# A change to a kernel

A Trainium2 kernel in raw Bass. Each change is traced through the code before it is run; then its result is given, and at the end why.

## The inputs

From the reference program:

~~~python
D_MODEL = 1024
BATCH = 1
SEQ = 256
DEPTH = 2
PLE_DIM = 256
D_FF = 2816
SB_HEADS = 8
SB_HEAD_DIM = 64
DF_HEADS = 4
DF_QK_DIM = 64
DF_V_DIM = 2 * DF_QK_DIM
SB_W = SB_HEADS * SB_HEAD_DIM
DF_QK_W = DF_HEADS * 2 * DF_QK_DIM
DF_W = DF_HEADS * DF_V_DIM
IN_SPLITS = (SB_W, SB_W, SB_W, DF_QK_W, DF_QK_W, DF_W, D_MODEL, D_MODEL)
D_IN = SB_W * 3 + DF_QK_W * 2 + DF_W + 2 * D_MODEL
BLOCK_Q = 128
ROPE_THETA = 10000.0
NORM_EPS = 1e-6
SUBLN_EPS = 1e-5
kernel_name = "hybrid_stickbreak_diffattn_macaron_trunk"
_drawn_inputs = setup_inputs
def setup_inputs(seed: int = 0) -> dict:
    key = jax.random.key(seed)
    ks = jax.random.split(key, 24)
    f32 = jnp.float32
    def w(k, shape, fan_in):
        return jax.random.normal(k, shape, f32) * (fan_in ** -0.5)
    def gain(k, n):
        return 1.0 + 0.05 * jax.random.normal(k, (DEPTH, n), f32)
    offsets = jax.random.randint(ks[2], (BATCH, 1), 0, SEQ, dtype=jnp.int32)
    positions = (jnp.arange(SEQ, dtype=jnp.int32)[None, :] + offsets).astype(jnp.int32)
    return {
        "x": jax.random.normal(ks[0], (BATCH, SEQ, D_MODEL), f32),
        "p": jax.random.normal(ks[1], (DEPTH, BATCH, SEQ, PLE_DIM), f32),
        "positions": positions,
        "ffn1_pre_g": gain(ks[3], D_MODEL),
        "ffn1_w_gu": w(ks[4], (DEPTH, D_MODEL, 2 * D_FF), D_MODEL),
        "ffn1_w_down": w(ks[5], (DEPTH, D_FF, D_MODEL), D_FF),
        "ffn1_post_g": gain(ks[6], D_MODEL),
        "mix_pre_g": gain(ks[7], D_MODEL),
        "w_in": w(ks[8], (DEPTH, D_MODEL, D_IN), D_MODEL),
        "diff_lambda": 0.1 * jax.random.normal(ks[9], (DEPTH, 4, DF_QK_DIM), f32),
        "diff_subln_g": gain(ks[10], DF_V_DIM),
        "w_branch_sb": w(ks[11], (DEPTH, SB_W, D_MODEL), SB_W),
        "w_branch_diff": w(ks[12], (DEPTH, DF_W, D_MODEL), DF_W),
        "w_out": w(ks[13], (DEPTH, D_MODEL, D_MODEL), D_MODEL),
        "mix_post_g": gain(ks[14], D_MODEL),
        "ffn2_pre_g": gain(ks[15], D_MODEL),
        "ffn2_w_gu": w(ks[16], (DEPTH, D_MODEL, 2 * D_FF), D_MODEL),
        "ffn2_w_down": w(ks[17], (DEPTH, D_FF, D_MODEL), D_FF),
        "ffn2_post_g": gain(ks[18], D_MODEL),
        "ple_pre_g": gain(ks[19], D_MODEL),
        "w_ple_gate": w(ks[20], (DEPTH, D_MODEL, D_MODEL), D_MODEL),
        "w_ple_proj": w(ks[21], (DEPTH, PLE_DIM, D_MODEL), PLE_DIM),
        "ple_post_g": gain(ks[22], D_MODEL),
    }
def setup_inputs(seed=0):
    import zlib
    import numpy as np
    out = dict(_drawn_inputs(seed))
    spreads = {}
    factors = {'ffn2_post_g': 3.184, 'ple_pre_g': 4.167}
    for name, (base, spread) in spreads.items():
        noise = np.random.default_rng([zlib.crc32(name.encode()), seed]).standard_normal(out[name].shape)
        drawn = base * np.exp(spread * noise) if base else spread * noise
        out[name] = __import__('jax').numpy.asarray(drawn.astype(out[name].dtype))
    for name, factor in factors.items():
        out[name] = (out[name] * factor).astype(out[name].dtype)
    return out
~~~

## The kernel

This version passes the check below. Parts that the changes do not touch are left out, as marked.

~~~python
import math
from contextlib import ExitStack
import numpy as np
import concourse.bass as bass
from concourse import mybir
ALU = mybir.AluOpType
ACT = mybir.ActivationFunctionType
AX_X = mybir.AxisListType.X
F32 = mybir.dt.float32
F32R = mybir.dt.float32r
BF16 = mybir.dt.bfloat16
I32 = mybir.dt.int32
P = 128
DEPTH, SEQ, D = 2, 256, 1024
PLE, FF = 256, 2816
SB_HEADS, SB_D = 8, 64
DF_HEADS, DF_D = 4, 64
DF_V = 2 * DF_D
THETA, EPS, SUB_EPS = 10000.0, 1e-6, 1e-5
NEG = -1.0e30
TT = SEQ // P
KD = D // P
FC = 256
NC = FF // FC
W = 512
SLOTS = 3
UNIT = 2048
U_FFN = 3 * NC
U_FFN1 = 0
U_WIN = U_FFN1 + U_FFN
U_BSB = U_WIN + 20
U_BDF = U_BSB + 2
U_WOUT = U_BDF + 2
U_FFN2 = U_WOUT + 4
U_PROJ = U_FFN2 + U_FFN
U_GATE = U_PROJ + 1
UNITS = U_GATE + 4
# ... lines 38 to 45 left out
FACTOR = (0.5, 1.0, 0.5, 1.0)
LAM_INIT = [0.8 - 0.6 * math.exp(-0.3 * n) for n in range(DEPTH)]
# ... lines 48 to 51 left out
def trunk_kernel(nc, a, out):
    with ExitStack() as ctx:
        def sb(name, shape, dt=F32):
            return ctx.enter_context(nc.sbuf_tensor(name, shape, dt))
        def sem(name):
            return ctx.enter_context(nc.semaphore(name))
        ps = ctx.enter_context(nc.psum_tensor("ps", [P, 8, W], F32))
        def bank(b):
            return ps[:, b, :]
        def pair(b):
            return ps[:, b:b + 2, :].rearrange("p b n -> p (b n)")
# ... lines 63 to 73 left out
        p_nat = sb("p_nat", [P, TT, PLE])
        tmp = sb("tmp", [P, TT, D])
# ... lines 76 to 88 stand in the diff
        r_pre = sb("r_pre", [P, TT])
        r_query = sb("r_query", [P, TT])
# ... lines 91 to 104 left out
        gates = sb("gates", [P, 2, TT, D])
# ... lines 106 to 131 left out
        turns = sb("turns", [P, TT, 32])
# ... lines 133 to 139 left out
        raw_in = [sem(f"raw_in{s}") for s in range(SLOTS)]
        hi_ready = sem("hi_ready")
        split_done = sem("split_done")
        units_used = sem("units_used")
        gu_done = sem("gu_done")
# ... lines 145 to 150 left out
        p_high = sem("p_high")
        p_split = sem("p_split")
# ... lines 153 to 159 stand in the diff
        pre_scale = sem("pre_scale")
        query_scale = sem("query_scale")
        squared_post = sem("squared_post")
# ... lines 163 to 165 left out
        win_done = sem("win_done")
# ... lines 167 to 194 left out
        d_square = sem("d_square")
# ... lines 196 to 209 left out
        layer_g = sem("layer_g")
# ... lines 211 to 213 left out
        lam_loaded = sem("lam_loaded")
# ... lines 215 to 219 left out
        d_lam = sem("d_lam")
        setup_step = sem("setup_step")
# ... lines 222 to 229 stand in the diff
        HT_BANK, P_BANK = 6, 7
        GU_BANK = (4, 5)
        WIN_BANK = ((4, 5), (2, 3))
        DOWN_PAIR = (0, 2)
        OUT_PAIR = (0, 6)
# ... lines 235 to 240 left out
        DF_BANK = (6, 7)
# ... lines 242 to 244 left out
        def wait_product(eng, done, count, i, u, t, c=0):
            if t == 0:
                eng.wait_ge(done, count)
            else:
                eng.wait_ge(units_used, UNITS * i + 3 * c + u + 1 + SLOTS)
        F_UNIT = (U_WIN - 1, U_FFN2 - 1, U_PROJ - 1, UNITS - 1)
# ... lines 251 to 256 stand in the diff
            sp_.dma_start(g_rows[64:66, :], a["diff_subln_g"]).then_inc(g_in, 16)
            def load(i, u, parts, c=0):
                sp_.wait_ge(split_done, UNITS * i + 3 * c + u + 1)
                for dst, src in parts:
                    sp_.dma_start(dst, src).then_inc(raw_in[slot(u)], 16)
# ... lines 262 to 277 left out
            with sp_.Fori(0, DEPTH) as i:
                load_ffn(i, U_FFN1, a["ffn1_w_gu"], a["ffn1_w_down"])
                for m in range(20):
                    dst = raw[:, slot(U_WIN + m), :].rearrange("p (k n) -> p k n", k=4)
                    r0, c0 = (m % 2) * 4 * P, (m // 2) * W
                    src = a["w_in"][bass.ds(i, 1), r0:r0 + 4 * P, c0:c0 + W].rearrange("o (k p) n -> p (o k) n", p=P)
# ... lines 284 to 301 left out
        def _(pool):
# ... lines 303 to 327 left out
            for c in (0, 256):
                pool.affine_select(out=mask_sb[:, c:c + P], in_=mask_sb[:, c:c + P], compare_op=ALU.is_gt,
                                   fill=NEG, base=0, pattern=[[1, P]], channel_multiplier=-1)
                last = pool.affine_select(out=mask_df[:, c:c + P], in_=mask_df[:, c:c + P],
# ... lines 332 to 348 left out
            def rope(i, k):
                for t in range(TT):
# ... lines 351 to 363 left out
                    pool.tensor_tensor(slab[:, t, :], slab_c[:, t, :], rope_b[:, t, :], ALU.add).then_inc(roped, 1)
            pool.wait_ge(rope_ready, 1)
            with pool.Fori(0, DEPTH) as i:
# ... lines 367 to 370 left out
                pool.tensor_tensor(r_query[:, :], r_pre[:, :], q_factor[:, :], ALU.mult).then_inc(query_scale, 1)
                rope(i, 0)
                rope(i, 1)
                for hd in range(DF_HEADS):
                    pool.wait_ge(d_square, 4 * i + hd + 1)
# ... lines 376 to 382 left out
        @block.scalar
        def _(act):
# ... lines 385 to 397 stand in the diff
                    if half == 0:
                        act.wait_ge(raw_in[s], 32 * (UNITS // 3) * i + 32 * c + 32 * (u // 3) + 32)
                        act.wait_ge(units_used, UNITS * i + 3 * c + u + 1)
                    pieces = 2 if ks == 4 and gain is not None else 1
                    n = UNIT // 2 // pieces
                    for k in range(pieces * half, pieces * half + pieces):
                        part = slice(k * n, (k + 1) * n)
                        if gain is None:
                            last = act.activation(w_hi[:, s, part], raw[:, s, part], ACT.Copy)
                        else:
                            g = gain + (k if ks > 1 else 0)
                            last = act.activation(w_hi[:, s, part], raw[:, s, part], ACT.Copy,
                                                  scale=g_layer[:, g:g + 1])
                    last.then_inc(hi_ready, 1)
            def high_inputs(i, q, t):
                for n in range(2):
                    idx = 2 * t + n
                    act.wait_ge(x_turned, 20 * i + 4 * q + idx + 1)
# ... lines 416 to 443 stand in the diff
                               ACT.Copy).then_inc(ht_high, 1)
            def high_last_ht(i, f, t):
# ... lines 446 to 449 left out
            def silu(i, f, step, u, t, c=0):
                wait_product(act, gu_done, 2 * NC * i + NC * f + step + 1, i, u, t, c)
# ... lines 452 to 458 stand in the diff
                act.wait_ge(pre_scale, 8 * i + 4 * f + 2)
                silu(i, f, 0, u0 + 1, 1)
                with act.Fori(1, NC - 1) as c:
                    high(i, u0 + 1, c=c)
                    high_ht(i, f, c - 1)
                    high(i, u0 + 2, g0, c=c)
# ... lines 465 to 481 left out
            def stick_softplus(i, m):
                hd = m - SB_Z0
                if 0 <= hd < SB_HEADS:
# ... lines 485 to 487 left out
                    act.activation(soft[:, hd % 2, :], soft[:, hd % 2, :], ACT.Exp, scale=-1.0).then_inc(s_exp, 1)
                    act.wait_ge(s_exp, SB_HEADS * i + hd + 1)
                    act.activation(soft[:, hd % 2, :], soft[:, hd % 2, :], ACT.Ln, bias=1.0).then_inc(s_log, 1)
            def diff_after(i, m):
                if m >= DF_Z0 and (m - DF_Z0) % 2 == 0 and (m - DF_Z0) // 2 < DF_HEADS:
                    hd = (m - DF_Z0) // 2
                    act.wait_ge(d_max, DF_HEADS * i + hd + 1)
                    for c in range(2):
                        for t, (lo, hi) in enumerate(((0, P), (P, 384))):
                            last = act.activation(prob[:, c, lo:hi], bank(DF_BANK[c])[:, lo:hi], ACT.Exp,
                                                  bias=neg_max[:, 2 * c + t:2 * c + t + 1],
                                                  accum_out=p_sum[:, 2 * c + t:2 * c + t + 1])
                    last.then_inc(d_exp, 1)
# ... lines 501 to 504 left out
            def diff_mid(i, m):
                if m >= DF_P0 and (m - DF_P0) % 2 == 0 and (m - DF_P0) // 2 < DF_HEADS:
                    hd = (m - DF_P0) // 2
# ... lines 508 to 513 stand in the diff
                    last.then_inc(d_square, 1)
            def keep(i, m):
# ... lines 516 to 520 left out
                for t in range(TT):
                    wait_product(act, win_done, 10 * i + j + 1, i, U_WIN + m, t)
                    src = bank(WIN_BANK[j % 2][t])
                    if j < 6:
# ... lines 525 to 527 left out
                        act.activation(slab[:, t, :], src, ACT.Copy, scale=r[:, t:t + 1]).then_inc(kept_act, 1)
                    else:
                        g, n = (j - 6) // 2, (j - 6) % 2
                        act.activation(gates[:, g, t, n * W:(n + 1) * W], src, ACT.Copy,
# ... lines 532 to 544 stand in the diff
                            for t in range(TT):
                                act.activation(gates[:, g, t, :], gates[:, g, t, :], ACT.Sigmoid).then_inc(gate_sig, 1)
# ... lines 547 to 566 left out
                high_inputs(i, 2, 1)
                high(i, U_WIN + 26)
                high(i, U_WIN + 27)
                high(i, U_FFN2, 16)
            def load_post(i, name, n, s):
                act.wait_ge(h_ready, 16 * i + 4 * n + 4)
# ... lines 573 to 612 stand in the diff
            dve.memset(freq[:, 1:2], float(np.float32(THETA ** (-1 / 32)))).then_inc(h_ready, 4)
            for j in range(2, 32):
                last = dve.memset(freq[:, j:j + 1], float(np.float32(THETA ** (-j / 32))))
            linked = [0]
            def link(ins):
                linked[0] += 1
                ins.then_inc(setup_step, 1)
# ... lines 620 to 631 stand in the diff
                last = dve.tensor_scalar(ang[:, t, :], freq[:, :], pos_f[:, t:t + 1], None, ALU.mult)
            link(last)
            link(dve.tensor_scalar(turns[:, :, :], ang[:, :, :], 1 / (2 * math.pi), ROUND, ALU.mult, ALU.add))
            link(dve.tensor_scalar(turns[:, :, :], turns[:, :, :], -ROUND, None, ALU.add))
            for part in TWO_PI:
                link(dve.scalar_tensor_tensor(out=ang[:, :, :], in0=turns[:, :, :], scalar=-part, in1=ang[:, :, :],
                                              op0=ALU.mult, op1=ALU.add))
            link(dve.tensor_scalar(ang[:, :, :], ang[:, :, :], PI_IN, -PI_IN, ALU.min, ALU.max))
# ... lines 640 to 656 stand in the diff
                for half in halves:
                    dve.wait_ge(hi_ready, 2 * UNITS * i + 6 * c + 2 * u + half + 1)
                    pieces = 2 if ks == 4 and gain is not None else 1
                    n = UNIT // 2 // pieces
                    for k in range(pieces * half, pieces * half + pieces):
                        part = slice(k * n, (k + 1) * n)
                        if gain is None:
                            last = dve.tensor_tensor(w_lo[:, s, part], raw[:, s, part], whi[:, part], ALU.subtract)
                        else:
                            g = gain + (k if ks > 1 else 0)
                            last = dve.scalar_tensor_tensor(out=w_lo[:, s, part], in0=raw[:, s, part],
                                                            scalar=g_layer[:, g:g + 1], in1=whi[:, part],
# ... lines 669 to 676 stand in the diff
                    dve.tensor_tensor(x_lo[part], bank(X_BANK[q][idx]).rearrange("p (k n) -> p k n", k=4),
                                      x_hi[part].bitcast(F32), ALU.subtract).then_inc(x_split, 1)
            def low_ht(i, f, c):
                dve.wait_ge(ht_high, 2 * HTS * i + HTS * f + c + 1)
                dve.tensor_tensor(ht_lo[:, :, :], bank(HT_BANK).rearrange("p (k n) -> p k n", k=2),
                                  ht_hi[:, :, :].bitcast(F32), ALU.subtract).then_inc(ht_split, 1)
            def low_last_ht(i, f, t):
                toks = slice(t * P, (t + 1) * P)
                dve.wait_ge(ht_high, 2 * HTS * i + HTS * f + NC + t)
                dve.tensor_tensor(x_lo[:, 0:2, toks], bank(HT_BANK).rearrange("p (k n) -> p k n", k=2)[:, :, toks],
                                  x_hi[:, 0:2, toks].bitcast(F32), ALU.subtract).then_inc(ht_split, 1)
            def product(i, f, c, t):
                dve.wait_ge(silu_done, 4 * NC * i + 2 * NC * f + 2 * c + t + 1)
                dve.scalar_tensor_tensor(out=glu[:, t, 1, :], in0=bank(GU_BANK[t])[:, FC:2 * FC],
# ... lines 691 to 697 stand in the diff
                with dve.Fori(1, NC - 1) as c:
                    low(i, u0 + 1, c=c)
                    low_ht(i, f, c - 1)
                    low(i, u0 + 2, g0, c=c)
# ... lines 702 to 713 left out
            def gained(i, n, src, t, k):
                dve.tensor_tensor(tmp[:, t, HALVES[k]], src[:, HALVES[k]], post_g[:, n % 2, HALVES[k]],
                                  ALU.mult).then_inc(scaled, 1)
            def wait_gained(i, n, t):
                dve.wait_ge(post_in[n % 2], 32 * i + 16 * (n // 2) + 16)
                if n < 3:
                    dve.wait_ge(squared_post, 8 * i + 2 * n + t + 1)
                else:
                    dve.wait_ge(ple_e, 2 * i + t + 1)
            def update_h(i, n, t, k):
                if k == 0:
                    dve.wait_ge(post_scale, 8 * i + 2 * n + t + 1)
                dve.wait_ge(scaled, 16 * i + 4 * n + 2 * t + k + 1)
# ... lines 727 to 746 stand in the diff
                    s = slice(n * W, (n + 1) * W)
                    dve.tensor_tensor(gates[:, 1, t, s], bank(Y_DF_PAIR[t] + n), gates[:, 1, t, s],
                                      ALU.mult).then_inc(gated_df, 1)
                for n in range(2):
# ... lines 751 to 753 left out
                    dve.tensor_tensor(gates[:, 0, t, s], gates[:, 0, t, s], gates[:, 1, t, s],
                                      ALU.add).then_inc(merged, 1)
            def mixer(i):
                for m in range(23):
# ... lines 758 to 763 left out
                    if m >= DF_P0 and (m - DF_P0) % 2 == 0 and (m - DF_P0) // 2 < DF_HEADS:
                        hd = (m - DF_P0) // 2
                        dve.wait_ge(d_scale, DF_HEADS * i + hd + 1)
                        for t in range(TT):
                            last = dve.tensor_scalar(o_df[:, t, hd * DF_V:(hd + 1) * DF_V],
# ... lines 769 to 780 stand in the diff
                            wait_product(dve, win_done, 10 * i + j + 1, i, U_WIN + m, t)
                            dve.tensor_scalar((v_sb, v_df)[j == DFV][:, t, :], bank(WIN_BANK[j % 2][t]),
                                              r_pre[:, t:t + 1], None, ALU.mult).then_inc(kept_dve, 1)
                    diff = m >= DF_Z0 and (m - DF_Z0) % 2 == 0 and (m - DF_Z0) // 2 < DF_HEADS
                    if diff:
                        hd = (m - DF_Z0) // 2
                        dve.wait_ge(d_score, DF_HEADS * i + hd + 1)
                        for c in range(2):
                            for t, (lo, hi) in enumerate(((0, P), (P, 384))):
                                last = dve.tensor_reduce(neg_max[:, 2 * c + t:2 * c + t + 1],
                                                         bank(DF_BANK[c])[:, lo:hi], AX_X, ALU.max, negate=True)
                        last.then_inc(d_max, 1)
                    if m in (9, 11):
                        k = (m - 9) // 2
                        dve.wait_ge(qk_turned, 4 * i + 2 + k + 1)
                        dve.tensor_copy((dfq_t, dfk_t)[k][:, :, :].rearrange("p k n -> p (k n)"),
                                        pair(QK_PAIR)).then_inc(df_turned, 1)
                    hd = m - SB_Z0
                    if 0 <= hd < SB_HEADS:
                        dve.wait_ge(s_log, SB_HEADS * i + hd + 1)
                        dve.scalar_tensor_tensor(out=sp[:, hd % 2, :], in0=bank(SB_BANK[hd % 2])[:, 0:384], scalar=0.0,
                                                 in1=soft[:, hd % 2, :], op0=ALU.max, op1=ALU.add
                                                 ).then_inc(s_soft, 1)
                    if diff:
                        hd = (m - DF_Z0) // 2
                        n = DF_HEADS * i + hd + 1
# ... lines 807 to 812 stand in the diff
                        for t, (lo, hi) in enumerate(((0, P), (P, 384))):
                            last = dve.tensor_scalar(prob[:, 1, lo:hi], prob[:, 1, lo:hi], neg_lr[:, t:t + 1],
                                                     None, ALU.mult)
                        last.then_inc(d_part, 1)
                        dve.wait_ge(d_part, n)
                        for t, (lo, hi) in enumerate(((0, P), (P, 384))):
                            last = dve.scalar_tensor_tensor(out=mixed[:, lo:hi], in0=prob[:, 0, lo:hi],
                                                            scalar=p_rec[:, t:t + 1], in1=prob[:, 1, lo:hi],
                                                            op0=ALU.mult, op1=ALU.add)
                        last.then_inc(d_mixed, 1)
                    if m == 16:
                        dve.wait_ge(os_high, i + 1)
                        dve.tensor_tensor(os_lo[:, :, :].rearrange("p k n -> p (k n)"), pair(OS_PAIR),
                                          os_hi[:, :, :].rearrange("p k n -> p (k n)").bitcast(F32),
                                          ALU.subtract).then_inc(os_split, 1)
                    if m == 20:
                        dve.wait_ge(od_high, i + 1)
                        dve.tensor_tensor(x_lo[:, 0:4, :].rearrange("p k n -> p (k n)"), pair(OD_PAIR),
                                          x_hi[:, 0:4, :].rearrange("p k n -> p (k n)").bitcast(F32),
                                          ALU.subtract).then_inc(od_split, 1)
                    if m == 21:
                        for t in range(TT):
                            dve.wait_ge(gate_sig, 4 * i + 4)
                            wait_product(dve, y_sb_done, i + 1, i, U_BSB + 1, t)
                            dve.tensor_tensor(gates[:, 0, t, :], pair(Y_SB_PAIR[t]), gates[:, 0, t, :],
                                              ALU.mult).then_inc(gated_sb, 1)
                merge(i, 0)
                low(i, U_WIN + 25, halves=(0,))
                low_inputs(i, 2, 0)
                low(i, U_WIN + 25, halves=(1,))
                merge(i, 1)
                low_inputs(i, 2, 1)
# ... lines 845 to 873 stand in the diff
                                      ).then_inc(ple_e, 1)
                    wait_gained(i, 3, t)
                    for k in range(2):
# ... lines 877 to 882 stand in the diff
            pe.wait_ge(g_in, 16 * 5)
            pe.transpose(bank(0)[:, 0:66], g_rows[0:66, :], ident[0:66, 0:66]).then_inc(cols_turned, 1)
            pe.transpose(bank(1)[:, 0:66], g_rows[0:66, :], ident[0:66, 0:66]).then_inc(units_used, SLOTS)
            def exact(dst, x_h, x_l, w_h, w_l, first, last):
# ... lines 887 to 907 left out
            def begin(i, u, c=0):
                pe.wait_ge(split_done, UNITS * i + 3 * c + u + 1 + SLOTS)
            def turn(i, q, idx):
                t, n = idx // 2, idx % 2
                if q == 2:
                    pe.wait_ge(merged, 4 * i + idx + 1)
                    src = gates[:, 0, t, :]
# ... lines 915 to 920 stand in the diff
                mm.then_inc(x_turned, 1)
            def turns(i, q, idxs, at):
                return {k: (lambda idx=idx: turn(i, q, idx)) for idx, k in zip(idxs, at)}
            def inputs(i, q, t, n):
                pe.wait_ge(x_split, 20 * i + 4 * q + 2 * t + n + 1)
            def by_tiles(i, u, product, done=None, before=None):
                for t in range(TT):
                    for s in range(2):
                        if t == 0:
                            begin(i, u + s)
                        mm = product(s, t, (before or {}).get((s, t)))
                        if t == 1:
                            mm.then_inc(units_used, 1)
                        elif s == 1 and done is not None:
                            mm.then_inc(done, 1)
# ... lines 936 to 950 left out
            def ffn(i, f, q, u0, before_last):
                def gate_up(u, half, step, c=0):
                    begin(i, u, c)
                    for t in range(TT):
# ... lines 955 to 957 left out
                        if half == 1 and t == 0:
                            mm.then_inc(gu_done, 1)
# ... lines 960 to 971 left out
                def first_gate_up(s, t, before):
                    inputs(i, q, t, s)
                    return wide(slot(u0 + s), bank(GU_BANK[t]), x_hi, x_lo, 4 * s, t, s == 0, s == 1, before)
                def last_down(s, t, before):
                    if s == 0:
                        pe.wait_ge(ht_split, 2 * HTS * i + HTS * f + NC - 1)
                    else:
# ... lines 979 to 985 stand in the diff
                    step(c, c)
                gate_up(u0 + 3 * NC - 4, 0, NC - 1)
                turn_ht(i, f, NC - 2)
                gate_up(u0 + 3 * NC - 3, 1, NC - 1)
                before_last()
                by_tiles(i, u0 + 3 * NC - 2, last_down, f_done, {
# ... lines 992 to 1059 left out
            def behind(i, m):
# ... lines 1061 to 1083 left out
                if m == 16:
                    pe.wait_ge(s_kept, SB_HEADS * (i + 1))
                    turn_four(pair(OS_PAIR), o_sb).then_inc(os_turned, 1)
                if m == 20:
                    pe.wait_ge(d_normed, DF_HEADS * (i + 1))
                    turn_four(pair(OD_PAIR), o_df).then_inc(od_turned, 1)
# ... lines 1090 to 1094 left out
            def mixer(i):
                def first_win(s, t, before):
                    inputs(i, 1, t, s)
                    return wide(slot(U_WIN + s), bank(WIN_BANK[0][t]), x_hi, x_lo, 4 * s, t, s == 0, s == 1, before)
                def last_df(s, t, before):
                    return deep(slot(U_BDF + s), Y_DF_PAIR[t], x_hi, x_lo, 2 * s, t, s == 0, s == 1, before)
                def w_out(u, s, t, before):
# ... lines 1102 to 1108 stand in the diff
                    begin(i, U_WIN + m)
                    for t in range(TT):
                        if half == 0 and j >= 2:
                            kept(i, j - 2, t)
                        mm = wide(slot(U_WIN + m), bank(WIN_BANK[j % 2][t]), x_hi, x_lo, 4 * half, t,
                                  half == 0, half == 1)
                        if half == 1 and t == 0:
                            mm.then_inc(win_done, 1)
# ... lines 1117 to 1139 left out
                by_tiles(i, U_WOUT + 2, lambda s, t, before: w_out(2, s, t, before), f_done,
                         {(1, 1): turns(i, 3, (0, 1), (1, 2))})
            NEXT_INPUT = {0: 1, 3: 4}
            def turn_p(i):
                pe.wait_ge(p_in, 16 * i + 16)
                for k in range(2):
                    for t in range(TT):
# ... lines 1147 to 1153 stand in the diff
                    turn(i, 0, idx)
                ffn(i, 0, 0, U_FFN1, lambda: None)
                pe.wait_ge(const_all, 1)
                mixer(i)
                ffn(i, 1, 3, U_FFN2, lambda: turn_p(i))
# ... lines 1159 to 1167 left out
                def gate(u, s, t, before):
                    inputs(i, 4, t, 1)
                    return deep(slot(U_GATE + u + s), GATE_PAIR[t], x_hi, x_lo, 2 * (u + s), t,
                                u + s == 0, u + s == 3, before)
# ... lines 1172 to 1191 left out
~~~

## The check

Each version is built for the chip and then run in the instruction-level simulator with its race detector on. The run must end, and the outputs must be finite and agree with the reference within bounds. A version can fail by a data race, a semaphore race, a deadlock, NaN or inf, wrong values, a read of memory that it has not written, or a refusal by the build. The simulator fills memory that was never written with NaN and refuses most reads of bytes that still belong to an earlier tile. The race detector takes semaphore waits and drains, with what follows from them, as order. Queue order serves between TensorE's matmuls and transposes, except in the row-tile case below; on another engine it does not order a compute instruction's write after an earlier compute instruction's read, whatever the distance. It also counts as data races, when nothing orders them, two engines on one PSUM bank and 32-partition quadrant, reads included; two matmuls from different row tiles of one tiling mode into one bank and quadrant; and two Pool instructions in which different Q7 cores both read or both write the same 16 partitions, the cores being counted from each operand's start partition. A wait on an engine's compute instruction covers its earlier compute instructions. Most reads of SBUF or PSUM bytes last written under another tensor's name are refused, padding included.

## Change 1, to the kernel above

~~~diff
--- before.py
+++ after.py
@@ -76,13 +76,16 @@
         squares = sb("squares", [P, D])
         post_g = sb("post_g", [P, 2, D])
         g_rows = sb("g_rows", [P, P])
-        g_cols = sb("g_cols", [P, 66])
+        g_cols = sb("g_cols", [P, 4, (DEPTH + 1) * KD])
+        g_sub = sb("g_sub", [P, DEPTH + 1])
         g_layer = sb("g_layer", [P, 33])
         lam_in = sb("lam_in", [P, DEPTH, 4, DF_D])
-        lam_pr = sb("lam_pr", [P, DEPTH, 2, DF_D])
-        lam_s = sb("lam_s", [P, DEPTH, 2])
-        lam_e = sb("lam_e", [P, DEPTH, 2])
-        neg_lams = sb("neg_lams", [P, DEPTH])
+        lam_layer = sb("lam_layer", [P, 4, DF_D])
+        lam_pr = sb("lam_pr", [P, 2, DF_D])
+        lam_s = sb("lam_s", [P, 2])
+        lam_e = sb("lam_e", [P, 2])
+        neg_inits = sb("neg_inits", [P, DEPTH + 1])
+        neg_init = sb("neg_init", [P, 1])
         neg_lam = sb("neg_lam", [P, 1])
         mean_pre = sb("mean_pre", [P, TT])
         ms_pre = sb("ms_pre", [P, TT])
@@ -153,7 +156,7 @@
         x_turned = sem("x_turned")
         x_high = sem("x_high")
         x_split = sem("x_split")
-        h_loaded = sem("h_loaded")
+        h_loaded = [sem(f"h_loaded{t}") for t in range(TT)]
         h_ready = sem("h_ready")
         squared_pre = sem("squared_pre")
         mean_done = sem("mean_done")
@@ -222,8 +225,9 @@
         angles = sem("angles")
         sines = sem("sines")
         rope_ready = sem("rope_ready")
-        lam_sum = sem("lam_sum")
+        lam_step = sem("lam_step")
         lam_exp = sem("lam_exp")
+        lam_known = sem("lam_known")
         blank = sem("blank")
         out_done = sem("out_done")
         X_BANK = ((0, 1, 2, 3), (6, 7, 0, 1), (4, 5, 2, 3), (2, 3, 0, 1), (0, 1, 2, 3))
@@ -251,6 +255,7 @@
         block = ctx.enter_context(nc.Block())
         @block.sync
         def _(sp_):
+            sp_.dma_start(h[:, 0, :], a["x"][0, 0:P, :]).then_inc(h_loaded[0], 16)
             for n, name in ((2, "ffn2_pre_g"), (3, "ple_pre_g")):
                 sp_.dma_start(g_rows[2 * KD * n:2 * KD * (n + 1), :],
                               a[name].rearrange("l (k p) -> (l k) p", p=P)).then_inc(g_in, 16)
@@ -385,13 +390,11 @@
             for n, name in ((0, "ffn1_pre_g"), (1, "mix_pre_g")):
                 act.dma_start(g_rows[2 * KD * n:2 * KD * (n + 1), :],
                               a[name].rearrange("l (k p) -> (l k) p", p=P)).then_inc(g_in, 16)
-            for t in range(TT):
-                act.dma_start(h[:, t, :], a["x"][0, t * P:(t + 1) * P, :]).then_inc(h_loaded, 16)
+            act.dma_start(h[:, 1, :], a["x"][0, P:2 * P, :]).then_inc(h_loaded[1], 16)
+            act.preload_act_table_set("silu_and_others")
             act.wait_ge(angles, 1)
             act.activation(rope_s[:, :, 32:64], ang[:, :, :], ACT.Sin)
             act.activation(rope_c[:, :, 0:32], cos_in[:, :, :], ACT.Sin).then_inc(sines, 1)
-            act.wait_ge(lam_sum, 1)
-            act.activation(lam_e[:, :, :], lam_s[:, :, :], ACT.Exp).then_inc(lam_exp, 1)
             def high(i, u, gain=None, ks=4, c=0, halves=(0, 1)):
                 s = slot(u)
                 for half in halves:
@@ -416,28 +419,30 @@
                     act.activation(x_hi[:, 4 * n:4 * n + 4, t * P:(t + 1) * P],
                                    bank(X_BANK[q][idx]).rearrange("p (k n) -> p k n", k=4),
                                    ACT.Copy).then_inc(x_high, 1)
-            def square_pre(i, n, t):
+            def square_pre(i, n, t, settled=None):
                 act.wait_ge(h_ready, 16 * i + 4 * n + 2 * t + 2)
+                if settled:
+                    act.wait_ge(*settled)
                 act.activation(squares[:, :], h[:, t, :], ACT.Square, scale=D ** -0.5,
                                accum_out=mean_pre[:, t:t + 1]).then_inc(squared_pre, 1)
-                act.wait_ge(squared_pre, 8 * i + 2 * n + t + 1)
-            def square_post(i, n, src, t):
+            def square_post(i, n, src, t, settled):
                 if n < 3:
                     wait_product(act, f_done, 4 * i + n + 1, i, F_UNIT[n], t)
                 else:
                     act.wait_ge(ple_e, 2 * i + t + 1)
-                act.activation(squares[:, :], src(t), ACT.Square, scale=D ** -0.5 / FACTOR[n],
+                act.wait_ge(*settled)
+                act.activation(squares[:, :], src, ACT.Square, scale=D ** -0.5 / FACTOR[n],
                                accum_out=mean_post[:, t:t + 1]).then_inc(squared_post, 1)
-                act.wait_ge(squared_post, 8 * i + 2 * n + t + 1)
-            def boundary(i, n, q, src, next_unit):
-                square_post(i, n, src, 0)
+            def boundary(i, n, q, pairs, settled, next_unit, unit_after):
+                square_post(i, n, pair(pairs[0]), 0, settled)
                 next_unit(0)
                 high_inputs(i, q, 0)
                 next_unit(1)
-                square_post(i, n, src, 1)
-                square_pre(i, n + 1, 0)
+                square_post(i, n, pair(pairs[1]), 1, (squared_post, 8 * i + 2 * n + 1))
+                square_pre(i, n + 1, 0, (squared_post, 8 * i + 2 * n + 2))
+                unit_after()
                 high_inputs(i, q, 1)
-                square_pre(i, n + 1, 1)
+                square_pre(i, n + 1, 1, (squared_pre, 8 * i + 2 * n + 3))
             def high_ht(i, f, c):
                 act.wait_ge(ht_turned, 2 * HTS * i + HTS * f + c + 1)
                 act.activation(ht_hi[:, :, :], bank(HT_BANK).rearrange("p (k n) -> p k n", k=2),
@@ -452,7 +457,6 @@
                 act.activation(glu[:, t, 0, :], bank(GU_BANK[t])[:, 0:FC], ACT.Silu,
                                scale=r_pre[:, t:t + 1]).then_inc(silu_done, 1)
             def ffn(i, f, u0, g0, next_unit):
-                high(i, u0 + 2, g0)
                 act.wait_ge(pre_scale, 8 * i + 4 * f + 1)
                 silu(i, f, 0, u0 + 1, 0)
                 high(i, u0 + 3, g0 + 4)
@@ -508,6 +512,8 @@
                     act.wait_ge(d_value, DF_HEADS * i + hd + 1)
                     if hd:
                         act.wait_ge(d_square, DF_HEADS * i + hd)
+                    else:
+                        act.wait_ge(squared_pre, 8 * i + 4)
                     for t in range(TT):
                         last = act.activation(squares[:, t * P:(t + 1) * P], bank(DF_BANK[1])[:, t * P:(t + 1) * P],
                                               ACT.Square, scale=DF_V ** -0.5, accum_out=mean_sub[:, t:t + 1])
@@ -532,13 +538,18 @@
                                        scale=r_pre[:, t:t + 1]).then_inc(kept_act, 1)
             def mixer(i):
                 for m in range(23):
-                    if m < 18:
+                    if m == 0:
+                        pass
+                    elif m < 18:
                         high(i, U_WIN + m + 2, 8 + 4 * (m % 2))
                     elif m in (20, 21):
                         high(i, U_WIN + m + 2, 32, ks=1)
                     else:
                         high(i, U_WIN + m + 2)
                     diff_mid(i, m)
+                    if m == 3:
+                        act.wait_ge(lam_step, 4 * i + 3)
+                        act.activation(lam_e[:, :], lam_s[:, :], ACT.Exp).then_inc(lam_exp, 1)
                     if m == 20:
                         act.wait_ge(kept_act, 16 * i + 16)
                         for g in range(2):
@@ -573,40 +584,63 @@
                 act.dma_start(post_g[:, s, :],
                               a[name][bass.ds(i, 1), :].rearrange("o n -> (o n)").partition_broadcast(P)
                               ).then_inc(post_in[s], 16)
+            act.wait_ge(layer_g, 1)
+            high(0, 0, 0)
+            high_inputs(0, 0, 0)
+            high(0, 1, 4)
+            square_pre(0, 0, 0)
+            high(0, 2, 0)
+            high_inputs(0, 0, 1)
+            square_pre(0, 0, 1, (squared_pre, 1))
             with act.Fori(0, DEPTH) as i:
-                act.wait_ge(layer_g, i + 1)
-                high(i, 0, 0)
-                high_inputs(i, 0, 0)
-                high(i, 1, 4)
-                high_inputs(i, 0, 1)
-                square_pre(i, 0, 0)
-                square_pre(i, 0, 1)
                 load_post(i, "ffn1_post_g", 0, 0)
                 load_post(i, "mix_post_g", 0, 1)
                 act.dma_start(p_nat[:, :, :], a["p"][bass.ds(i, 1), 0, :, :].rearrange(
                     "o (t p) n -> p (o t) n", p=P)).then_inc(p_in, 16)
                 ffn(i, 0, U_FFN1, 0, lambda: high(i, U_WIN, 8))
-                boundary(i, 0, 1, lambda t: pair(DOWN_PAIR[t]), lambda n: high(i, U_WIN + 1, 12, halves=(n,)))
+                boundary(i, 0, 1, DOWN_PAIR, (squared_pre, 8 * i + 2),
+                         lambda n: high(i, U_WIN + 1, 12, halves=(n,)), lambda: high(i, U_WIN + 2, 8))
                 load_post(i, "ffn2_post_g", 1, 0)
                 act.preload_act_table_set("natural_log_exp_and_others")
                 act.wait_ge(pre_scale, 8 * i + 4)
                 mixer(i)
-                boundary(i, 1, 3, lambda t: pair(OUT_PAIR[t]), lambda n: high(i, U_FFN2 + 1, 20, halves=(n,)))
+                boundary(i, 1, 3, OUT_PAIR, (d_square, 4 * i + 4),
+                         lambda n: high(i, U_FFN2 + 1, 20, halves=(n,)), lambda: high(i, U_FFN2 + 2, 16))
                 load_post(i, "ple_post_g", 2, 1)
+                act.preload_act_table_set("silu_and_others")
                 ffn(i, 1, U_FFN2, 16, lambda: high(i, U_PROJ))
                 act.wait_ge(p_turned, i + 1)
                 act.activation(p_hi[:, :, :], bank(P_BANK).rearrange("p (k n) -> p k n", k=2),
                                ACT.Copy).then_inc(p_high, 1)
-                boundary(i, 2, 4, lambda t: pair(DOWN_PAIR[t]),
-                         lambda n: high(i, U_GATE, 24, ks=2, halves=(n,)))
-                for s in range(1, 4):
-                    high(i, U_GATE + s, 24 + 2 * s, ks=2)
-                for t in range(TT):
+                boundary(i, 2, 4, DOWN_PAIR, (squared_pre, 8 * i + 6),
+                         lambda n: high(i, U_GATE, 24, ks=2, halves=(n,)), lambda: high(i, U_GATE + 1, 26, ks=2))
+                high(i, U_GATE + 2, 28, ks=2)
+                high(i, U_GATE + 3, 30, ks=2)
+                def gate(t):
                     act.wait_ge(pre_scale, 8 * i + 7 + t)
                     wait_product(act, f_done, 4 * i + 4, i, F_UNIT[3], t)
                     act.activation(gates[:, 0, t, :], pair(GATE_PAIR[t]), ACT.Sigmoid,
                                    scale=r_pre[:, t:t + 1]).then_inc(ple_sig, 1)
-                    square_post(i, 3, lambda t: gates[:, 1, t, :], t)
+                with act.If(i < DEPTH - 1):
+                    act.wait_ge(layer_g, i + 2)
+                    high(i + 1, 0, 0)
+                act.preload_act_table_set("sigmoid_and_others")
+                gate(0)
+                square_post(i, 3, gates[:, 1, 0, :], 0, (squared_pre, 8 * i + 8))
+                with act.If(i < DEPTH - 1):
+                    high(i + 1, 1, 4)
+                    high_inputs(i + 1, 0, 0)
+                gate(1)
+                with act.If(i < DEPTH - 1):
+                    square_pre(i + 1, 0, 0, (squared_post, 8 * i + 7))
+                    act.wait_ge(squared_pre, 8 * i + 9)
+                    high(i + 1, 2, 0, halves=(0,))
+                act.preload_act_table_set("silu_and_others")
+                square_post(i, 3, gates[:, 1, 1, :], 1, (squared_post, 8 * i + 7))
+                with act.If(i < DEPTH - 1):
+                    high(i + 1, 2, 0, halves=(1,))
+                    high_inputs(i + 1, 0, 1)
+                    square_pre(i + 1, 0, 1, (squared_post, 8 * i + 8))
         @block.vector
         def _(dve):
             dve.memset(freq[:, 0:1], 1.0).then_inc(split_done, SLOTS)
@@ -620,12 +654,19 @@
                 dve.wait_ge(setup_step, linked[0])
             link(last)
             dve.wait_ge(cols_turned, 1)
-            dve.tensor_copy(g_cols[:, 0:64], bank(0)[:, 0:64])
+            dve.tensor_copy(g_cols[:, :, 0:DEPTH * KD], bank(0)[:, 0:64].rearrange("p (n k) -> p n k", n=4))
             for n in range(DEPTH):
-                last = dve.tensor_scalar(g_cols[:, 64 + n:65 + n], bank(0)[:, 64 + n:65 + n], 1.0 - LAM_INIT[n],
+                dve.memset(neg_inits[:, n:n + 1], -LAM_INIT[n])
+                last = dve.tensor_scalar(g_sub[:, n:n + 1], bank(0)[:, 64 + n:65 + n], 1.0 - LAM_INIT[n],
                                          None, ALU.mult)
             last.then_inc(cols_kept, 1)
             dve.wait_ge(cols_kept, 1)
+            def start_layer(i):
+                dve.tensor_copy(neg_init[:, :], neg_inits[:, bass.ds(i, 1)])
+                dve.tensor_copy(g_layer[:, 32:33], g_sub[:, bass.ds(i, 1)])
+                dve.tensor_copy(g_layer[:, 0:32].rearrange("p (n k) -> p n k", n=4),
+                                g_cols[:, :, bass.ds(i * KD, KD)]).then_inc(layer_g, 1)
+            start_layer(0)
             dve.wait_ge(pos_in, 16 * TT)
             link(dve.tensor_copy(pos_f[:, :], pos_i[:, :]))
             for t in range(TT):
@@ -640,17 +681,9 @@
             link(dve.scalar_tensor_tensor(out=cos_in[:, :, :], in0=ang[:, :, :], scalar=-1.0, in1=ang[:, :, :],
                                           op0=ALU.mult, op1=ALU.min))
             dve.tensor_scalar(cos_in[:, :, :], cos_in[:, :, :], math.pi / 2, None, ALU.add).then_inc(angles, 1)
-            dve.wait_ge(lam_loaded, 16)
-            link(dve.tensor_tensor(lam_pr[:, :, :, :], lam_in[:, :, 0::2, :], lam_in[:, :, 1::2, :], ALU.mult))
-            dve.tensor_reduce(lam_s[:, :, :], lam_pr[:, :, :, :], AX_X, ALU.add).then_inc(lam_sum, 1)
             dve.wait_ge(sines, 1)
             dve.tensor_scalar(rope_s[:, :, 0:32], rope_s[:, :, 32:64], -1.0, None, ALU.mult)
             dve.tensor_copy(rope_c[:, :, 32:64], rope_c[:, :, 0:32]).then_inc(rope_ready, 1)
-            dve.wait_ge(lam_exp, 1)
-            link(dve.tensor_tensor(neg_lams[:, :], lam_e[:, :, 1], lam_e[:, :, 0], ALU.subtract))
-            for n in range(DEPTH):
-                last = dve.tensor_scalar(neg_lams[:, n:n + 1], neg_lams[:, n:n + 1], -LAM_INIT[n], None, ALU.add)
-            link(last)
             def low(i, u, gain=None, ks=4, c=0, halves=(0, 1)):
                 s = slot(u)
                 whi = w_hi[:, s, :].bitcast(F32)
@@ -669,8 +702,8 @@
                                                             op0=ALU.mult, op1=ALU.subtract)
                     if half:
                         last.then_inc(split_done, 1)
-            def low_inputs(i, q, t):
-                for n in range(2):
+            def low_inputs(i, q, t, halves=(0, 1)):
+                for n in halves:
                     idx = 2 * t + n
                     dve.wait_ge(x_high, 20 * i + 4 * q + idx + 1)
                     part = (slice(None), slice(4 * n, 4 * n + 4), slice(t * P, (t + 1) * P))
@@ -691,7 +724,6 @@
                                          scalar=r_pre[:, t:t + 1], in1=glu[:, t, 0, :],
                                          op0=ALU.mult, op1=ALU.mult).then_inc(prod_done, 1)
             def ffn(i, f, u0, g0, next_unit):
-                low(i, u0 + 2, g0)
                 product(i, f, 0, 0)
                 low(i, u0 + 3, g0 + 4)
                 product(i, f, 0, 1)
@@ -727,20 +759,21 @@
                 dve.scalar_tensor_tensor(out=h[:, t, HALVES[k]], in0=tmp[:, t, HALVES[k]],
                                          scalar=r_post[:, t:t + 1], in1=h[:, t, HALVES[k]],
                                          op0=ALU.mult, op1=ALU.add).then_inc(h_ready, 1)
-            def boundary(i, n, q, pairs, next_unit):
+            def boundary(i, n, q, pairs, next_unit, unit_after):
                 wait_gained(i, n, 0)
                 for k in range(2):
                     gained(i, n, pair(pairs[0]), 0, k)
                     update_h(i, n, 0, k)
                 next_unit(0)
                 low_inputs(i, q, 0)
+                next_unit(1)
                 wait_gained(i, n, 1)
-                gained(i, n, pair(pairs[1]), 1, 0)
-                next_unit(1)
-                update_h(i, n, 1, 0)
-                gained(i, n, pair(pairs[1]), 1, 1)
-                update_h(i, n, 1, 1)
-                low_inputs(i, q, 1)
+                for k in range(2):
+                    gained(i, n, pair(pairs[1]), 1, k)
+                    update_h(i, n, 1, k)
+                for k in range(2):
+                    unit_after(k)
+                    low_inputs(i, q, 1, (k,))
             def merge(i, t):
                 wait_product(dve, y_df_done, i + 1, i, U_BDF + 1, t)
                 for n in range(2):
@@ -769,12 +802,31 @@
                                                      bank(DF_BANK[1])[:, t * P:(t + 1) * P], r_sub[:, t:t + 1],
                                                      None, ALU.mult)
                         last.then_inc(d_normed, 1)
-                    if m < 18:
+                    if m == 0:
+                        pass
+                    elif m < 18:
                         low(i, U_WIN + m + 2, 8 + 4 * (m % 2))
                     elif m in (20, 21):
                         low(i, U_WIN + m + 2, 32, ks=1)
                     else:
                         low(i, U_WIN + m + 2)
+                    if m == 1:
+                        dve.wait_ge(lam_loaded, 16)
+                        dve.tensor_copy(lam_layer[:, :, :].rearrange("p f d -> p (f d)"),
+                                        lam_in[:, bass.ds(i, 1), :, :].rearrange("p l f d -> p (l f d)")
+                                        ).then_inc(lam_step, 1)
+                        dve.wait_ge(lam_step, 4 * i + 1)
+                        dve.tensor_tensor(lam_pr[:, :, :], lam_layer[:, 0::2, :], lam_layer[:, 1::2, :], ALU.mult
+                                          ).then_inc(lam_step, 1)
+                        dve.wait_ge(lam_step, 4 * i + 2)
+                        dve.tensor_reduce(lam_s[:, :], lam_pr[:, :, :], AX_X, ALU.add).then_inc(lam_step, 1)
+                    if m == 4:
+                        dve.wait_ge(lam_exp, i + 1)
+                        dve.tensor_tensor(neg_lam[:, :], lam_e[:, 1:2], lam_e[:, 0:1], ALU.subtract
+                                          ).then_inc(lam_step, 1)
+                        dve.wait_ge(lam_step, 4 * i + 4)
+                        dve.tensor_tensor(neg_lam[:, :], neg_lam[:, :], neg_init[:, :], ALU.add
+                                          ).then_inc(lam_known, 1)
                     if m in (5, 11):
                         j = m // 2
                         for t in range(TT):
@@ -807,6 +859,7 @@
                         dve.wait_ge(d_exp, n)
                         dve.reciprocal(p_rec[:, :], p_sum[:, :]).then_inc(d_rec, 1)
                         dve.wait_ge(d_rec, n)
+                        dve.wait_ge(lam_known, i + 1)
                         dve.tensor_scalar(neg_lr[:, :], p_rec[:, 2:4], neg_lam[:, 0:1], None, ALU.mult
                                           ).then_inc(d_lam, 1)
                         dve.wait_ge(d_lam, n)
@@ -845,29 +898,28 @@
                 low(i, U_WIN + 26)
                 low(i, U_WIN + 27)
                 low(i, U_FFN2, 16)
+            low(0, 0, 0)
+            low_inputs(0, 0, 0)
+            low(0, 1, 4)
+            for k in range(2):
+                low(0, 2, 0, halves=(k,))
+                low_inputs(0, 0, 1, (k,))
             with dve.Fori(0, DEPTH) as i:
-                dve.tensor_copy(neg_lam[:, :], neg_lams[:, bass.ds(i, 1)])
-                dve.tensor_copy(g_layer[:, 32:33], g_cols[:, bass.ds(i + 64, 1)])
-                dve.tensor_copy(g_layer[:, 0:32].rearrange("p (n k) -> p n k", n=4),
-                                g_cols[:, 0:64].rearrange("p (n l k) -> p n (l k)", n=4, l=DEPTH)[
-                                    :, :, bass.ds(i * KD, KD)]).then_inc(layer_g, 1)
-                dve.wait_ge(layer_g, i + 1)
-                low(i, 0, 0)
-                low_inputs(i, 0, 0)
-                low(i, 1, 4)
-                low_inputs(i, 0, 1)
                 ffn(i, 0, U_FFN1, 0, lambda: low(i, U_WIN, 8))
-                boundary(i, 0, 1, DOWN_PAIR, lambda n: low(i, U_WIN + 1, 12, halves=(n,)))
+                boundary(i, 0, 1, DOWN_PAIR, lambda n: low(i, U_WIN + 1, 12, halves=(n,)),
+                         lambda n: low(i, U_WIN + 2, 8, halves=(n,)))
                 mixer(i)
-                boundary(i, 1, 3, OUT_PAIR, lambda n: low(i, U_FFN2 + 1, 20, halves=(n,)))
+                boundary(i, 1, 3, OUT_PAIR, lambda n: low(i, U_FFN2 + 1, 20, halves=(n,)),
+                         lambda n: low(i, U_FFN2 + 2, 16, halves=(n,)))
                 ffn(i, 1, U_FFN2, 16, lambda: low(i, U_PROJ))
                 dve.wait_ge(p_high, i + 1)
                 dve.tensor_tensor(p_lo[:, :, :], bank(P_BANK).rearrange("p (k n) -> p k n", k=2),
                                   p_hi[:, :, :].bitcast(F32), ALU.subtract).then_inc(p_split, 1)
-                boundary(i, 2, 4, DOWN_PAIR, lambda n: low(i, U_GATE, 24, ks=2, halves=(n,)))
-                for s in range(1, 4):
-                    low(i, U_GATE + s, 24 + 2 * s, ks=2)
-                for t in range(TT):
+                boundary(i, 2, 4, DOWN_PAIR, lambda n: low(i, U_GATE, 24, ks=2, halves=(n,)),
+                         lambda n: low(i, U_GATE + 1, 26, ks=2, halves=(n,)))
+                low(i, U_GATE + 2, 28, ks=2)
+                low(i, U_GATE + 3, 30, ks=2)
+                def embed(t):
                     dve.wait_ge(ple_sig, 2 * i + t + 1)
                     wait_product(dve, e_done, i + 1, i, U_PROJ, t)
                     dve.tensor_tensor(gates[:, 1, t, :], pair(E_PAIR[t]), gates[:, 0, t, :], ALU.mult
@@ -877,6 +929,21 @@
                         gained(i, 3, gates[:, 1, t, :], t, k)
                     for k in range(2):
                         update_h(i, 3, t, k)
+                with dve.If(i < DEPTH - 1):
+                    dve.wait_ge(split_done, UNITS * (i + 1) + SLOTS)
+                    start_layer(i + 1)
+                    dve.wait_ge(layer_g, i + 2)
+                    low(i + 1, 0, 0)
+                embed(0)
+                with dve.If(i < DEPTH - 1):
+                    low(i + 1, 1, 4, halves=(0,))
+                    low_inputs(i + 1, 0, 0)
+                    low(i + 1, 1, 4, halves=(1,))
+                embed(1)
+                with dve.If(i < DEPTH - 1):
+                    for k in range(2):
+                        low(i + 1, 2, 0, halves=(k,))
+                        low_inputs(i + 1, 0, 1, (k,))
         @block.tensor
         def _(pe):
             pe.wait_ge(const_id, 1)
@@ -915,6 +982,8 @@
                 else:
                     pe.wait_ge(h_ready, 16 * i + 4 * (q - (q > 2)) + idx + 1)
                     src = h[:, t, :]
+                if q == 0:
+                    pe.wait_ge(h_loaded[t], 16)
                 for k in range(4):
                     mm = pe.transpose(bank(X_BANK[q][idx])[:, k * P:(k + 1) * P],
                                       src[:, (4 * n + k) * P:(4 * n + k + 1) * P], ident[:, :])
@@ -979,7 +1048,7 @@
                         pe.wait_ge(ht_split, 2 * HTS * i + HTS * f + NC + t)
                     xh, xl = (x_hi, x_lo) if s else (ht_hi, ht_lo)
                     return deep(slot(u0 + 3 * NC - 2 + s), DOWN_PAIR[t], xh, xl, 0, t, False, s == 1, before)
-                by_tiles(i, u0, first_gate_up, gu_done, {(1, 0): turns(i, q, (2,), (3,)),
+                by_tiles(i, u0, first_gate_up, gu_done, {(1, 0): turns(i, q, (2,), (3 if q == 0 else 2,)),
                                                          (0, 1): turns(i, q, (3,), (1,))})
                 step(1, 1, first=True)
                 with pe.Fori(2, NC - 1) as c:
@@ -1102,7 +1171,7 @@
                     inputs(i, 2, t, u // 2)
                     return deep(slot(U_WOUT + u + s), OUT_PAIR[t], x_hi, x_lo, 2 * (u + s), t,
                                 u + s == 0, u + s == 3, before)
-                by_tiles(i, U_WIN, first_win, win_done, {(1, 0): turns(i, 1, (2,), (3,)),
+                by_tiles(i, U_WIN, first_win, win_done, {(1, 0): turns(i, 1, (2,), (2,)),
                                                          (0, 1): turns(i, 1, (3,), (1,))})
                 for m in range(2, 20):
                     j, half = m // 2, m % 2
@@ -1147,7 +1216,6 @@
                         mm = pe.transpose(bank(P_BANK)[:, k * SEQ + t * P:k * SEQ + (t + 1) * P],
                                           p_nat[:, t, k * P:(k + 1) * P], ident[:, :])
                 mm.then_inc(p_turned, 1)
-            pe.wait_ge(h_loaded, 16 * TT)
             pe.wait_ge(cols_kept, 1)
             with pe.Fori(0, DEPTH) as i:
                 for idx in range(2):
~~~

### Trace

1. Hunks in order.
- SBUF: `g_cols` becomes [P,4,24]; new `g_sub`, `lam_layer`, `neg_inits`, `neg_init`; per-layer `lam_pr`, `lam_s`, `lam_e`.
- `h_loaded` split per tile; `lam_sum` replaced by `lam_step`, `lam_known`.
- SP loads `h[:,0]`; ACT loads `h[:,1]`, preloads silu tables, loses the setup Exp.
- ACT `square_pre`/`square_post` swap trailing waits for `settled`; `boundary` gains `unit_after`.
- ACT `ffn` drops `high(u0+2)`; `diff_mid` waits `squared_pre`; mixer skips m=0, Exp at m=3.
- ACT layer head peeled; next head under `If`.
- DVE: `start_layer`, lambda work moved to m=1 and 4, `boundary` reordered, head peeled.
- PE: `h_loaded[t]` wait in `turn`, turn 2 index 3→2, global `h_loaded` wait dropped.

2. Does every first reader of `h` still wait for the load? The old order was: PE `wait_ge(h_loaded, 32)`, transposes, `x_turned`, ACT `high_inputs(i,0,0)` and `high_inputs(i,0,1)`, then both squares.
- `h_ready` does not carry the load. The printed `dve.memset(freq[:, 1:2]...).then_inc(h_ready, 4)` seeds it.
- New: `square_pre(0,0,0)` follows `high_inputs(0,0,0)`, which waits `x_turned` ≥ 1, 2. Turns 0 and 1 sit behind `h_loaded[0]` ≥ 16.
- `square_pre(0,0,1)` follows `high_inputs(0,0,1)`, `x_turned` ≥ 3, 4, behind `h_loaded[1]`.
- Each semaphore has one DMA. Both tiles are covered, and DVE's `update_h` lies downstream.

3. Gains.
- Bank 0 column 16n + 8l + k, viewed with n=4, goes to `g_cols[:, n, 0:16]`. `ds(i*8, 8)` reads 0..7 and 8..15; columns 16..23 and index DEPTH are never read, because `start_layer(i+1)` runs only for i=0.
- The memsets of `neg_inits` precede `last`, and `cols_kept` covers them.
- `start_layer(0)` writes `g_layer`. DVE's own wait on `layer_g` is gone, but `low(0,0,0)` waits `hi_ready`, raised by ACT after `wait_ge(layer_g, 1)`. Ordered through ACT.
- `start_layer(1)` overwrites `g_layer` after `split_done` ≥ 99+3 (UNITS = 33+20+2+2+4+33+1+4 = 99). That is the increment of `low(U_GATE+3)`, which waited on ACT's last `high`. Both readers are finished.
- `neg_init` was last read by the `lam_known` instruction, which DVE waits on.

4. Writes to `squares` on ACT, layer 0, per boundary n.
- `square_post(t0)` settles on the last previous writer: `squared_pre` 2 (n=0), `d_square` 4 (n=1), `squared_pre` 6 (n=2).
- Then `squared_post` 2n+1, `squared_post` 2n+2, `squared_pre` 2n+3: each names the writer just before.
- `diff_mid` hd=0 waits `squared_pre` 4, the last square of boundary 0.
- Tail, i=0: post(3,t0) waits pre 8 and gives post 7; `square_pre(1,0,0)` waits post 7 and gives pre 9, waited at once; post(3,t1) gives post 8; `square_pre(1,0,1)` waits post 8 and gives pre 10. Layer 1 boundary 0 waits 8+2 = 10.
- Tail, i=1: post 15 is waited before post 16.
The chain has no gap.

5. `mean_pre`/`r_pre` with early squares. `square_pre(1,0,0)` now precedes post(3,t1) in ACT order. Their consumer is in the Pool lines 367–382, mostly left out.
- If Pool takes post(3,t1) before pre(1,0,0), ACT still reaches post(3,t1) without waiting on `pre_scale`.
- `r_pre[0]` is rewritten after `gate(0)`, whose `ple_sig` leads through `embed(0)` to `h_ready` 18, waited by the square.
- `r_pre[1]` is rewritten after `square_pre(1,0,1)`, which waits `h_ready` 20, downstream of `gate(1)`.

6. Unit counts. `hi_ready` and `split_done` count units in order.
- Both engines emit 0,1,2 in the head; `ffn` starts at u0+3; boundary adds U_WIN+1 and +2; mixer starts at m=1 with U_WIN+3; U_FFN2+1, +2; U_GATE..+3; then 99, 100, 101. No unit is lost or repeated.
- `slot(u)`: 99 = 3·33, so i+1 maps to the same slots.

7. Deadlock from the early `unit_after`? `high(u)` waits `units_used` ≥ u+1 with seed 3, which means unit u−3 is consumed.
- `high(U_WIN+2)` needs U_WIN−1, the last down unit. `square_post(t1)` has already waited on it.
- DVE `unit_after(0)` needs ACT's `high`, which follows `square_pre(t0)` and `h_ready` from DVE's earlier updates. `low_inputs(k=0)` needs the first `x_high` from `high_inputs(q,1)`, which needs turn 2. Turn 2 needs `h_ready` (done) and `begin(u+1)`, met by `next_unit(1)` earlier; at q = 1 and 3 turn 3 also waits for the `x_split` that `low_inputs(k=0)` raises, and only `low_inputs(k=1)` needs turn 3. No cycle.
- `high(0,2,0)` needs `units_used` 3, the seed. Of the tile-1 turns, turn 2 needs units 0 and 1 only; turn 3 also waits for an `x_split` that comes behind `high(0,2,0)` and the first half of unit 2's `low`.

8. Tail, i=0.
- `high(1,0,0)` needs `units_used` 100, unit 96 consumed; `high(1,1,4)` needs 101, unit 97; `high(1,2,0)` needs 102, unit 98. `gate(0)` and `gate(1)` wait on the gate products. Lines 1159–1167 and 1172–1191 are left out; by `by_tiles` these units need only split units ≤ 98 and `x_split` of q=4, all issued earlier.
- DVE `low(1,0,0)` precedes `embed(0)`; ACT's `high(1,0,0)` precedes `gate(0)` and needs `layer_g` 2.
- `high_inputs(1,0,0)` precedes `gate(1)`. It needs PE turns 0 and 1 of layer 1, which need `h_ready` 17, 18 from `embed(0)`. `embed(0)` needs `ple_sig` 1 and `squared_post` 7, both earlier.
- DVE `low_inputs(1,0,0)` precedes `embed(1)` and needs only that `x_high`.
- `high_inputs(1,0,1)` needs `h_ready` 19, 20 from `embed(1)`, needing post 8, issued before it. Progress holds.

9. PSUM in the tail. Turns 0 and 1 of layer 1 write banks 0 and 1 while `gate(1)` and `embed(1)` have yet to read `GATE_PAIR[1]` and `E_PAIR[1]`. The passing PE code waited only on `h_ready` 17, 18 there too, and those counts follow `embed(0)` alone in both versions. The bank constants are left out.
- ACT and DVE on X banks are ordered by `x_high`.
- `x_hi` is overwritten after `x_turned`, which covers PE's earlier gate matmuls.

10. Boundary on DVE. `gained` and `update_h` keep their count order (t0k0, t0k1, t1k0, t1k1). Turn 2 moves one position earlier in the (1,0) product. It writes X_BANK[1][2] = 0 or X_BANK[3][2] = 0, the first bank of pair t0, behind `h_ready` for idx 2, later than all t0 reads. Lines 887–907, which interpret the index, are left out; index 2 is already used in the w_out call.

11. Lambda.
- `lam_step` per layer: copy 1, product 2, reduce 3, subtract 4. The waits 4i+1..4i+4 match.
- ACT at m=3 waits 4i+3, raised at DVE m=1 after `low(U_WIN+3)`, which needs only ACT m=1. DVE m=4 waits ACT m=3.
- Value: e1 − e0 − init, as before.
- Layer 1 rewrites: `lam_e` behind `lam_step` 7, after DVE's wait on 4; `lam_s` after `lam_exp` 1; `neg_lam` after `d_lam` waits.
- `lam_known` is waited at m ≥ DF_Z0 by the engine that raises it at m=4. DF_Z0 is left out; `dfk_t` is only copied at m=11, so the differential scores come later than 4.
- Exp lies in the preloaded `natural_log_exp_and_others` set.

12. Weighing. No printed line shows a race, miscount or cycle. The riskiest accesses are the `g_layer` overwrite, closed by `dve.wait_ge(split_done, UNITS * (i + 1) + SLOTS)`, and the `squares` chain, closed by the `settled` waits. The residual risk is in the unseen bank constants, the Pool code and the new `If` blocks. The forecast is a pass.

Verdict before the run: it passes the check (chance of passing: 66 in 100).

### Result

The version passed the check.

## Why change 1 passed

A near version failed with a data race:

~~~text
RaceCondition: Single-core race (core 0)
WRITE(g_layer) without proper synchronization with prior op READ(g_layer) which is DVE instruction #576, but this WRITE is only synchronized with DVE instructions through #575.
[cut]
~~~

From that version to this one:

~~~diff
--- before.py
+++ after.py
@@ -931,4 +931,5 @@
                         update_h(i, 3, t, k)
                 with dve.If(i < DEPTH - 1):
+                    dve.wait_ge(split_done, UNITS * (i + 1) + SLOTS)
                     start_layer(i + 1)
                     dve.wait_ge(layer_g, i + 2)
~~~

The weakest place is the tail of layer 0, where the change moves `start_layer(i + 1)` directly behind `low(i, U_GATE + 3, 30, ks=2)` on VectorE. That `low` reads `scalar=g_layer[:, g:g + 1]` (columns 30 and 31), and `start_layer` overwrites `g_layer[:, 0:32]` and `g_layer[:, 32:33]`. By the check's rule, queue order on an engine other than TensorE does not order a write after an earlier read. A wait on an engine's compute instruction covers its earlier compute instructions.

The line `dve.wait_ge(split_done, UNITS * (i + 1) + SLOTS)` closes it. `split_done` is seeded with 3 and gains one per unit, so 99 + 3 = 102 is the increment on the last instruction of unit 98, `U_GATE + 3`. That instruction waited on `hi_ready`, so ScalarE's `high` reads are covered too.

The near version lacks this line. Its message reports a write of `g_layer` synchronized only with DVE instructions through #575, against a DVE read at #576. The message does not name the read. It is likely the first piece of `low(i, U_GATE + 2, 28, ks=2)` (column 28). ScalarE's `high` of unit 98 waits for `units_used` ≥ 99, which is unit 95 consumed. That appears to carry order only through the last `low_inputs` of the boundary, so both later `low` calls stay uncovered. The wait on 102 covers both. In the original kernel the copies came after the embedding loop, where DVE's own waits on `scaled` covered the earlier reads. The move left those waits behind. The Trainium skill, "VectorE: DVE Perf Modes", measures same-engine read-after-write only. Harm from this write-after-read on a chip is not run.

The trace in hindsight. Step 3 decided it. It set the `g_layer` overwrite against `split_done` ≥ 102 and tied that count to `low(i, U_GATE + 3, 30, ks=2)`. Step 12 named the same wait as the closing line.

Several steps rested on left-out lines. Step 5 needed the Pool consumer of `mean_pre`, step 8 the PE gate products, and step 9 `GATE_PAIR` and `E_PAIR`. Step 10 needed the meaning of the `turns` index. Steps 6 and 11 inferred `slot(u)` and `DF_Z0`. The pass settles these doubts for the simulator only; it also settles the build's acceptance of the new `If` blocks.

To carry over. When a per-layer reload of a buffer is moved earlier on VectorE, find the last read of that buffer on the same engine. Confirm that a semaphore wait covering that read still stands between it and the write, since the waits that used to cover it may now come after.
